# Hybrid transformer block: gated delta rule, convolution branch, gated merges, MLP

A Trainium2 kernel in raw Bass, and a series of changes to it. Each change is traced through the code, then its result is given.

The kernel runs a whole block over 1152 rows (1024 prompt rows and eight 16-row streams) as a chain of phases, each with its own semaphores and an `nc.Block` in which every engine has its own instruction list. Most large matmuls go through `product`, which takes each operand as a rounded part `hi` and a remainder `lo` and sums three matmuls per tile into PSUM; the DMA queue loads weights, the scalar engine rounds them and the vector engine forms the remainder. `delta` works through 128-row chunks, refining the blocks `ti` and `tt` level by level in PSUM banks 0 to 2, and `merge` adds two gated projections into `mixed`. SBUF is laid out by hand with `at`, so `rows` and `mixed` share the bytes at `self.mem.h` at different times. Inside a block of this kernel only `then_inc` and `wait_ge` pairs order the engines, and apart from matmuls, which complete in program order, two dependent instructions of one engine need such a pair or an explicit drain too.

## The inputs

The reference program's inputs, by name, type and shape:

~~~text
x_prompt: float32 [1, 1024, 1024]
x_sample: float32 [8, 16, 1024]
state_conv_a: float32 [1, 8, 2, 512]
state_conv_qkv: float32 [1, 8, 3, 1536]
state_delta: float32 [1, 8, 4, 128, 128]
norm1_g: float32 [1, 1024]
w_in: float32 [1, 1024, 5640]
conv_a_w: float32 [1, 3, 512]
w_a_out: float32 [1, 512, 1024]
conv_qkv_w: float32 [1, 4, 1536]
a_log: float32 [1, 4]
dt_bias: float32 [1, 4]
onorm_g: float32 [1, 128]
w_b_out: float32 [1, 512, 1024]
w_o: float32 [1, 1024, 1024]
norm2_g: float32 [1, 1024]
w_up: float32 [1, 1024, 4096]
w_down: float32 [1, 4096, 1024]
final_g: float32 [1024]
~~~

## The kernel

This version passes the check below. Parts that the changes do not touch are left out, as marked.

~~~python
from contextlib import ExitStack
import numpy as np
import concourse.bass as bass
from concourse import mybir
ACT = mybir.ActivationFunctionType
ALU = mybir.AluOpType
F32 = mybir.dt.float32
F32R = mybir.dt.float32r
P = 128
D = 1024
KD = D // P
ROWS_P, STREAMS, SLEN = 1024, 8, 16
ROWS = ROWS_P + STREAMS * SLEN
RT = ROWS // P
NT = 3
NW = ROWS // NT
WA = 512
TA = WA // P
H = 4
WQKV = 1536
TQ = WQKV // P
COL_QKV, COL_Z, COL_BA = 3 * WA, 3 * WA + WQKV, 3 * WA + WQKV + 512
COL_GA = COL_BA + 2 * H
COL_GB = COL_GA + D
FF = 4096
FC = 512
NFC = FF // FC
EPS = 1e-6
LEVELS = 7
LEVELS_S = 4
NEG = -1.0e30
C_ID, C_ONE, C_INC, C_NEG, C_STR, C_BLK, C_LEV = 0, 128, 256, 512, 768, 1024, 1152
C_SEQ = C_LEV + LEVELS * P
C_END = C_SEQ + STREAMS
V_G1, V_G2, V_CQ, V_CA, V_ON = 0, KD, 2 * KD, 2 * KD + 4 * TQ, 2 * KD + 4 * TQ + 3 * TA
V_END = V_ON + 1
# ... lines 37 to 67 left out
def build(nc, x_prompt, x_sample, state_conv_a, state_conv_qkv, state_delta, norm1_g, w_in, conv_a_w,
# ... lines 69 to 72 left out
    def at(name, shape, dt, offset):
        n_names[0] += 1
        return nc.alloc_sbuf_tensor_at(f"{name}_{n_names[0]}", shape, dt, offset=offset)
    with ExitStack() as stack:
        ps = stack.enter_context(nc.psum_tensor("ps", [P, 8, 512], F32))
# ... lines 78 to 92 left out
        rows = at("rows", [P, RT, D], F32, mem.h)
        qkv = at("qkv", [P, 3 * H, ROWS], F32, mem.q)
        ident = con[:, C_ID:C_ID + P]
        ones = con[:, C_ONE:C_ONE + P]
        b = Builder(nc, stack, ps, at, mem, con, vec, ba, stat, half, hist_q, hist_a, xn_hi, xn_lo,
                    rows, qkv, ident, ones)
        b.setup(table, norm1_g, norm2_g, conv_qkv_w, conv_a_w, onorm_g, state_conv_qkv, state_conv_a,
                x_prompt, x_sample)
        b.norm(V_G1)
        b.project_qkv(w_in)
        b.states_out(4, TQ, p_conv_qkv, s_conv_qkv)
        b.delta(a_log, dt_bias, state_delta, p_delta, s_delta)
        b.recycle()
        b.gate_o(w_in)
        b.merge("b", w_in, w_b_out)
        b.branch_a(w_in)
        b.states_out(3, TA, p_conv_a, s_conv_a)
        b.merge("a", w_in, w_a_out)
        b.recycle()
        b.residual(w_o, x_prompt, x_sample)
        b.norm(V_G2)
        b.mlp(w_up, w_down)
        b.final(final_g, y_prompt, y_sample)
class Builder:
    def __init__(self, nc, stack, ps, at, mem, con, vec, ba, stat, half, hist_q, hist_a, xn_hi, xn_lo,
                 rows, qkv, ident, ones):
        self.nc, self.stack, self.ps, self.at, self.mem = nc, stack, ps, at, mem
        self.con, self.vec, self.ba, self.stat, self.half = con, vec, ba, stat, half
        self.hist_q, self.hist_a, self.xn_hi, self.xn_lo = hist_q, hist_a, xn_hi, xn_lo
        self.rows, self.qkv, self.ident, self.ones = rows, qkv, ident, ones
        self.n_sems, self.live = 0, []
    def sems(self, *names):
        self.n_sems += 1
        made = [self.nc.alloc_semaphore(name=f"{n}_{self.n_sems}") for n in names]
        self.live += made
        return made
    def recycle(self):
        self.nc.clear_and_free_semaphores(self.live)
        self.live = []
        self.nc.all_engine_barrier()
    def three(self, s):
        return self.ps[:, 3 * s:3 * s + 3, 0:NW]
    def product(self, out_set, k_tiles, w_hi, w_lo, x_hi, x_lo):
        nc = self.nc
        for g in range(NT):
            rows = slice(g * NW, (g + 1) * NW)
            for k in range(k_tiles):
                for n, (w, x) in enumerate(((w_hi, x_hi), (w_hi, x_lo), (w_lo, x_hi))):
                    last = nc.tensor.matmul(self.ps[:, 3 * out_set + g, 0:NW], w(k), x[:, k, rows],
                                            start=(k == 0 and n == 0), stop=(k == k_tiles - 1 and n == 2))
        return last
    def setup(self, table, norm1_g, norm2_g, conv_qkv_w, conv_a_w, onorm_g, state_conv_qkv,
              state_conv_a, x_prompt, x_sample):
        nc, ps = self.nc, self.ps
        vrow = self.at("vrow", [V_END, P], F32, self.mem.t)
        qrow = self.at("qrow", [STREAMS * 3, WQKV], F32, self.mem.q)
        arow = self.at("arow", [STREAMS * 2, WA], F32, self.mem.k)
        loaded, x_in, turned, moved, half_set = self.sems("loaded", "x_in", "turned", "moved", "half_set")
        with nc.Block() as block:
            @block.sync
            def _(sp):
                sp.dma_start(self.con[:, :], table[:, :]).then_inc(loaded, 16)
                for col, src in ((V_G1, norm1_g.rearrange("l (f p) -> (l f) p", p=P)),
                                 (V_G2, norm2_g.rearrange("l (f p) -> (l f) p", p=P)),
                                 (V_CQ, conv_qkv_w.rearrange("l w (f p) -> (l w f) p", p=P)),
                                 (V_CA, conv_a_w.rearrange("l w (f p) -> (l w f) p", p=P)),
                                 (V_ON, onorm_g)):
                    sp.dma_start(vrow[col:col + src.shape[0], :], src).then_inc(loaded, 16)
                sp.dma_start(qrow[:, :], state_conv_qkv.rearrange("l s t c -> (l s t) c")).then_inc(loaded, 16)
                sp.dma_start(arow[:, :], state_conv_a.rearrange("l s t c -> (l s t) c")).then_inc(loaded, 16)
                sp.dma_start(self.rows[:, 0:RT - 1, :],
                             x_prompt[0].rearrange("(r p) d -> p r d", p=P)).then_inc(x_in, 16)
                sp.dma_start(self.rows[:, RT - 1, :], x_sample.rearrange("s t d -> (s t) d")).then_inc(x_in, 16)
                sp.wait_ge(x_in, 32)
            @block.tensor
            def _(pe):
                pe.wait_ge(loaded, 16 * 8)
                nc.tensor.transpose(ps[:, 0, 0:V_END], vrow[:, :], self.con[0:V_END, C_ID:C_ID + V_END])
                for f in range(TQ):
                    nc.tensor.transpose(ps[:, 1, f * 24:f * 24 + 24], qrow[:, f * P:(f + 1) * P],
                                        self.con[0:24, C_ID:C_ID + 24])
                for f in range(TA):
                    last = nc.tensor.transpose(ps[:, 2, f * 16:f * 16 + 16], arow[:, f * P:(f + 1) * P],
                                               self.con[0:16, C_ID:C_ID + 16])
                last.then_inc(turned, 1)
            @block.vector
            def _(dve):
                nc.vector.memset(self.half[:, 0:44], -0.5).then_inc(half_set, 1)
                nc.vector.memset(self.half[:, 44:80], 0.5).then_inc(half_set, 1)
                dve.wait_ge(turned, 1)
                nc.vector.tensor_copy(self.vec[:, :], ps[:, 0, 0:V_END]).then_inc(moved, 1)
                nc.vector.tensor_copy(self.hist_q[:, :, :],
                                      ps[:, 1, 0:TQ * 24].rearrange("p (f t) -> p f t", t=24)).then_inc(moved, 1)
                nc.vector.tensor_copy(self.hist_a[:, :, :],
                                      ps[:, 2, 0:TA * 16].rearrange("p (f t) -> p f t", t=16)).then_inc(moved, 1)
# ... lines 188 to 242 left out
    def ring(self, slots, raw_at, split_at):
        raw = self.at("w_raw", [P, slots, 1024], F32, raw_at)
        hi = self.at("w_hi", [P, slots, 1024], F32R, split_at)
        lo = self.at("w_lo", [P, slots, 1024], F32R, split_at + slots * 4096)
        return raw, hi, lo
# ... lines 248 to 252 left out
    def project_qkv(self, w_in):
        nc, ps = self.nc, self.ps
        L, S0 = padded(4)
        A = L - 3
# ... lines 257 to 269 left out
        STEPS = 7
# ... lines 271 to 387 left out
    def states_out(self, width, tiles, prompt_out, sample_out):
        nc, ps = self.nc, self.ps
        n = width - 1
        m = n * (1 + STREAMS)
        back = self.at("state_rows", [m, tiles * P], F32, self.mem.t)
        turned, copied, stored = self.sems("turned", "copied", "stored")
        per = 4
        with nc.Block() as block:
            @block.tensor
            def _(pe):
                for f in range(tiles):
                    last = nc.tensor.transpose(ps[0:m, f // per, f % per * P:(f % per + 1) * P],
                                               self.tail[:, f, 0:m], self.ident)
                last.then_inc(turned, 1)
            @block.vector
            def _(dve):
                dve.wait_ge(turned, 1)
                nc.vector.tensor_copy(back[:, :].rearrange("p (b c) -> p b c", c=per * P),
                                      ps[0:m, 0:tiles // per, 0:per * P]).then_inc(copied, 1)
            @block.sync
            def _(sp):
                sp.wait_ge(copied, 1)
                sp.dma_start(prompt_out.rearrange("l b t c -> (l b t) c"), back[0:n, :]).then_inc(stored, 16)
                sp.dma_start(sample_out.rearrange("l s t c -> (l s t) c"), back[n:m, :]).then_inc(stored, 16)
                sp.wait_ge(stored, 32)
    def delta(self, a_log, dt_bias, state_delta, p_delta, s_delta):
# ... lines 414 to 438 left out
            def _(sp):
                sp.dma_start(alog[:, :], a_log.to_broadcast([P, H])).then_inc(loaded, 16)
                sp.dma_start(dtb[:, :], dt_bias.to_broadcast([P, H])).then_inc(loaded, 16)
# ... lines 442 to 520 left out
                nc.tensor.matmul(ps[:, 2, 0:H * (RT - 1)], self.ones, gp, start=True, stop=True)
                nc.tensor.matmul(ps[:, 2, H * (RT - 1):H * RT], con[:, C_BLK:C_BLK + P], gs, start=True, stop=True)
                nc.tensor.matmul(ps[:, 3, 0:STREAMS * H], self.ones, gseq[:, :, :].rearrange("p s c -> p (s c)"),
                                 start=True, stop=True).then_inc(pe_done, 1)
        B_KK, B_PP, B_GB, B_KR = 0, 1, 2, 3
        bank = lambda n: ps[:, n, :].rearrange("p (h c) -> p h c", c=P)
        def chunks(lo_chunk, hi_chunk, kind):
            levels = LEVELS_S if kind else LEVELS
            (staged, grown, dec_done, exp_done, strict, masked, prod1, prod2, ft_done, inputs, qg_done, t_init, lx, ly, lt,
             lc, lcd, wk_done, nwk_done, u_done, w_done, o_done, o_out, s_done, s_decayed, s_out, s_zero, stored) = self.sems(
                "staged", "grown", "dec_done", "exp_done", "strict", "masked", "prod1", "prod2", "ft_done", "inputs",
                "qg_done", "t_init", "level_x", "level_y", "level_t", "level_copied_a", "level_copied_d", "wk_done",
                "nwk_done", "u_done", "w_done", "o_done", "o_out", "s_done", "s_decayed", "s_out", "s_zero", "stored")
# ... lines 534 to 538 left out
            if kind:
                nwx = at("nwx", [P, STREAMS, P], F32, self.mem.t)
                wx = at("wx", [P, STREAMS, P], F32, self.mem.t + 4096)
                s_all = at("s_all", [P, H, STREAMS, P], F32, t[0])
                s_in, nwx_done, wx_done = self.sems("s_in", "nwx_done", "wx_done")
                heads = range(H)
            def loop(eng, body):
                if hi_chunk - lo_chunk == 1:
                    body(0, lo_chunk)
                else:
                    with eng.Fori(0, hi_chunk - lo_chunk) as i:
                        body(i, i + lo_chunk)
            def part(which, n):
                return qkv[:, which * H:(which + 1) * H, bass.ds(n * P, P)]
            with nc.Block() as block:
                if kind:
                    @block.sync
# ... lines 556 to 564 left out
                else:
                    @block.sync
                    def _(sp):
                        sp.wait_ge(s_out, hi_chunk - lo_chunk)
                        sp.dma_start(p_delta[0, 0].rearrange("h k v -> k h v"), state[:, :, :]).then_inc(stored, 16)
                        sp.wait_ge(stored, 16)
                @block.gpsimd
                def _(pool):
                    if kind:
                        nc.gpsimd.memset(nwx[:, :, :], 0.0).then_inc(s_zero, 1)
                    else:
                        nc.gpsimd.memset(state[:, :, :], 0.0).then_inc(s_zero, 1)
                    def body(i, n):
                        if not kind:
                            pool.wait_ge(s_done, i)
                        nc.gpsimd.tensor_copy(kst[:, :, :], part(1, n)).then_inc(staged, 1)
                        nc.gpsimd.tensor_copy(qst[:, :, :], part(0, n)).then_inc(staged, 1)
                        nc.gpsimd.tensor_copy(vst[:, :, :], part(2, n)).then_inc(staged, 1)
                        nc.gpsimd.tensor_tensor(ug[:, :, :], tri[:, None, :].to_broadcast([P, H, P]),
                                                v["g"][:, bass.ds(n, 1), :].rearrange("p r (h o) -> p (r h) o", o=1)
                                                .to_broadcast([P, H, P]), ALU.mult).then_inc(grown, 1)
                        pool.wait_ge(dec_done, 2 * i + 1)
                        nc.gpsimd.tensor_tensor(dif[:, :, :], dif[:, :, :], neg, ALU.add).then_inc(masked, 1)
                        pool.wait_ge(exp_done, 2 * i + 2)
                        nc.gpsimd.tensor_tensor(dstr[:, :, :], dec[:, :, :], stri, ALU.mult).then_inc(strict, 1)
                        nc.gpsimd.tensor_tensor(qg[:, :, :], qst[:, :, :], egb[:, :, :], ALU.mult).then_inc(qg_done, 1)
                        pool.wait_ge(ft_done, 2 * i + 1)
                        nc.gpsimd.tensor_tensor(ft[:, :, :], idb, ft[:, :, :], ALU.subtract).then_inc(ft_done, 1)
                        if not kind:
                            pool.wait_ge(o_done, i + 1)
                            pool.wait_ge(s_zero, 1)
                            nc.gpsimd.tensor_tensor(state[:, :, :], state[:, :, :],
                                                    v["egl"][:, bass.ds(n, 1), :].rearrange("p r (h o) -> p (r h) o", o=1)
                                                    .to_broadcast([P, H, P]), ALU.mult).then_inc(s_decayed, 1)
                    loop(pool, body)
                @block.scalar
                def _(act):
                    def body(i, n):
                        act.wait_ge(prod1, 3 * i + 1)
                        act.wait_ge(dec_done, 2 * i + 1)
                        nc.scalar.activation(egb[:, :, :], bank(B_GB), ACT.Exp).then_inc(exp_done, 1)
                        act.wait_ge(masked, i + 1)
                        nc.scalar.activation(dec[:, :, :], dif[:, :, :], ACT.Exp).then_inc(exp_done, 1)
                        for l in range(levels):
                            act.wait_ge(lt, levels * i + l + 1)
                            nc.scalar.copy(ti[:, :, :], bank(B_PP)).then_inc(lc, 1)
                        act.wait_ge(wk_done, i + 1)
                        nc.scalar.activation(nwk[:, :, :], bank(B_KR), ACT.Copy, scale=-1.0).then_inc(nwk_done, 1)
                        act.wait_ge(o_done, i + 1)
                        nc.scalar.copy(part(0, n), bank(B_PP)).then_inc(o_out, 1)
                    loop(act, body)
                @block.vector
                def _(dve):
                    def per_row(name, n):
                        return v[name][:, bass.ds(n, 1), :].rearrange("p r (h o) -> p (r h) o", o=1).to_broadcast([P, H, P])
                    def body(i, n):
                        tensor = nc.vector.tensor_tensor
                        dve.wait_ge(prod1, 3 * i + 1)
                        tensor(dif[:, :, :], bank(B_GB), per_row("gc", n), ALU.subtract).then_inc(dec_done, 1)
                        nc.vector.tensor_copy(ti[:, :, :], idb).then_inc(t_init, 1)
                        nc.vector.tensor_copy(tt[:, :, :], idb).then_inc(t_init, 1)
                        dve.wait_ge(prod1, 3 * i + 2)
                        tensor(kp[:, :, :], bank(B_KR), per_row("eg", n), ALU.mult).then_inc(inputs, 1)
                        tensor(kt[:, :, :], bank(B_KR), per_row("ekt", n), ALU.mult).then_inc(inputs, 1)
                        dve.wait_ge(strict, i + 1)
                        tensor(ft[:, :, :], bank(B_KK), dstr[:, :, :], ALU.mult).then_inc(prod2, 1)
                        dve.wait_ge(prod2, i + 1)
                        tensor(ft[:, :, :], ft[:, :, :], per_row("sigma", n), ALU.mult).then_inc(ft_done, 1)
                        tensor(pt[:, :, :], bank(B_PP), dec[:, :, :], ALU.mult).then_inc(dec_done, 1)
                        dve.wait_ge(prod1, 3 * i + 3)
                        tensor(vp[:, :, :], bank(B_GB), per_row("vr", n), ALU.mult).then_inc(inputs, 1)
                        for l in range(levels):
                            lev = con[:, None, C_LEV + l * P:C_LEV + (l + 1) * P].to_broadcast([P, H, P])
                            dve.wait_ge(lx, levels * i + l + 1)
                            tensor(yy[:, :, :], bank(B_KK), lev, ALU.mult).then_inc(ly, 1)
                            dve.wait_ge(lt, levels * i + l + 1)
                            nc.vector.tensor_copy(tt[:, :, :], bank(B_GB)).then_inc(lcd, 1)
                        if not kind:
                            dve.wait_ge(u_done, i + 1)
                            tensor(ww[:, :, :], bank(B_KK), per_row("sigma", n), ALU.mult).then_inc(w_done, 1)
                            dve.wait_ge(s_done, i + 1)
                            dve.wait_ge(s_decayed, i + 1)
                            tensor(state[:, :, :], bank(B_GB), state[:, :, :], ALU.add).then_inc(s_out, 1)
                        else:
                            dve.wait_ge(nwk_done, 1)
                            dve.wait_ge(s_zero, 1)
                            for h in heads:
                                if h:
                                    dve.wait_ge(u_done, h)
                                diag = nwx[:, :, :].rearrange("p s c -> p (s c)")
                                for s in range(STREAMS):
                                    ins = nc.vector.tensor_copy(nwx[:, s, s * SLEN:(s + 1) * SLEN],
                                                                nwk[:, h, s * SLEN:(s + 1) * SLEN])
                                    ins.then_inc(nwx_done, 1)
                            dve.wait_ge(u_done, H)
                            tensor(ww[:, :, :], bank(B_KK), per_row("sigma", n), ALU.mult).then_inc(w_done, 1)
                            dve.wait_ge(w_done, 1)
                            for h in heads:
                                if h:
                                    dve.wait_ge(s_done, h)
                                tensor(wx[:, :, :], ww[:, h, None, :].to_broadcast([P, STREAMS, P]),
                                       con[:, C_SEQ:C_END, None].to_broadcast([P, STREAMS, P]), ALU.mult
                                       ).then_inc(wx_done, 1)
                                dve.wait_ge(o_done, 1)
                                if h:
                                    dve.wait_ge(s_out, 2 * h)
                                tensor(s_all[:, h, :, :], s_all[:, h, :, :],
                                       egls[:, :, h:h + 1].to_broadcast([P, STREAMS, P]), ALU.mult).then_inc(s_decayed, 1)
                                dve.wait_ge(s_decayed, h + 1)
                                dve.wait_ge(s_done, h + 1)
                                for x in range(2):
                                    tensor(s_all[:, h, 4 * x:4 * x + 4, :], s_all[:, h, 4 * x:4 * x + 4, :],
                                           bank(4 + x), ALU.add).then_inc(s_out, 1)
                    loop(dve, body)
                @block.tensor
                def _(pe):
                    def body(i, n):
                        mm = nc.tensor.matmul
                        if not kind:
                            pe.wait_ge(o_out, i)
                            pe.wait_ge(s_out, i)
                        pe.wait_ge(grown, i + 1)
                        mm(ps[:, B_GB, :], self.ones, ug[:, :, :].rearrange("p h c -> p (h c)"),
                           start=True, stop=True).then_inc(prod1, 1)
                        pe.wait_ge(staged, 3 * i + 3)
# ... lines 690 to 703 left out
                        for l in range(levels):
                            if l:
                                pe.wait_ge(lc, levels * i + l)
                            for h in range(H):
                                last = mm(bank(B_KK)[:, h, :], ft[:, h, :], ti[:, h, :], start=True, stop=True)
                            last.then_inc(lx, 1)
                            if l:
                                pe.wait_ge(lcd, levels * i + l)
                            pe.wait_ge(ly, levels * i + l + 1)
                            for h in range(H):
                                mm(bank(B_PP)[:, h, :], tt[:, h, :], yy[:, h, :], start=True, stop=True)
                                last = mm(bank(B_GB)[:, h, :], yy[:, h, :], tt[:, h, :], start=True, stop=True)
                            last.then_inc(lt, 1)
                        pe.wait_ge(lcd, levels * i + levels)
                        for h in range(H):
                            last = mm(bank(B_KR)[:, h, :], kp[:, h, :], tt[:, h, :], start=True, stop=True)
                        last.then_inc(wk_done, 1)
                        pe.wait_ge(lc, levels * i + levels)
                        if not kind:
                            pe.wait_ge(s_zero, 1)
                            pe.wait_ge(nwk_done, i + 1)
                            for h in range(H):
                                mm(bank(B_KK)[:, h, :], tt[:, h, :], vp[:, h, :], start=True, stop=False)
                                last = mm(bank(B_KK)[:, h, :], nwk[:, h, :], state[:, h, :], start=False, stop=True)
# ... lines 728 to 816 left out
    def gate_o(self, w_in):
# ... lines 818 to 829 left out
        with nc.Block() as block:
# ... lines 831 to 838 left out
            def _(act):
                for u in range(H + 1):
# ... lines 841 to 845 left out
                    if u:
# ... lines 847 to 851 left out
                        act.wait_ge(z_free, f + 1)
                        nc.scalar.activation(self.y_hi[:, f, :], gated[:, :], ACT.Copy, scale=0.5).then_inc(y_hi_done, 1)
            @block.vector
            def _(dve):
# ... lines 856 to 882 left out
    def merge(self, branch, w_in, w_out):
# ... lines 884 to 886 left out
        spare = self.mem.q if first else self.mem.v
        raw = self.at("g_raw", [P, 3, 1024], F32, spare)
        hi = self.at("g_hi", [P, 3, 1024], F32R, self.mem.t)
        lo = self.at("g_lo", [P, 3, 1024], F32R, self.mem.t + 12288)
        th = self.at("th_g", [P, ROWS], F32, spare + 12288)
        prod = self.at("gated_y", [P, ROWS], F32, self.mem.t + 24576)
        if first:
            self.mixed = self.at("mixed", [P, KD, ROWS], F32, self.mem.h)
        mixed = self.mixed
        raw_ready = self.sems("raw_ready0", "raw_ready1", "raw_ready2")
        hi_done = self.sems("hi_done0", "hi_done1", "hi_done2")
        lo_done = self.sems("lo_done0", "lo_done1", "lo_done2")
        gate_done, y_done, tanh_done, merged, gated = self.sems("gate_done", "y_done", "tanh_done", "merged", "gated")
        cols = w_in[0].rearrange("(k p) c -> p k c", p=P)
        outs = w_out[0].rearrange("(k p) c -> p k c", p=P)
        wide = lambda a: a.rearrange("p (g r) -> p g r", r=NW)
        N = KD // 2
        later = lambda i: not (isinstance(i, int) and i == 0)
        with nc.Block() as block:
# ... lines 906 to 946 left out
            def _(dve):
# ... lines 948 to 950 left out
                def gate(m):
                    dve.wait_ge(tanh_done, m + 1)
                    dve.wait_ge(y_done, m + 1)
                    out = mixed[:, bass.ds(m, 1), :].rearrange("p f (g r) -> p (f g) r", r=NW)
                    if first:
                        nc.vector.scalar_tensor_tensor(out, wide(th[:, :]), 1.0, self.three(0), ALU.add, ALU.mult
                                                       ).then_inc(merged, 1)
                    else:
                        dve.wait_ge(gated, m)
                        nc.vector.scalar_tensor_tensor(wide(prod[:, :]), wide(th[:, :]), 1.0, self.three(0),
                                                       ALU.add, ALU.mult).then_inc(merged, 1)
                        dve.wait_ge(merged, m + 1)
                        nc.vector.tensor_tensor(out, out, wide(prod[:, :]), ALU.add).then_inc(gated, 1)
                rest(0, 0)
                rest(0, 2)
# ... lines 966 to 975 left out
            def _(pe):
                def pair(i):
                    for s in range(2):
                        pe.wait_ge(lo_done[s], i + 1)
                        if later(i) or s:
                            pe.wait_ge(tanh_done, 2 * i + s)
                        self.product(1, KD, lambda k: hi[:, s, k * P:(k + 1) * P],
                                     lambda k: lo[:, s, k * P:(k + 1) * P], self.xn_hi, self.xn_lo
                                     ).then_inc(gate_done, 1)
                        pe.wait_ge(lo_done[2], i + 1)
                        if later(i) or s:
                            pe.wait_ge(merged, 2 * i + s)
                        self.product(0, 4, lambda k: hi[:, 2, (2 * k + s) * P:(2 * k + s + 1) * P],
                                     lambda k: lo[:, 2, (2 * k + s) * P:(2 * k + s + 1) * P], self.y_hi, self.y_lo
                                     ).then_inc(y_done, 1)
# ... lines 991 to 993 left out
    def branch_a(self, w_in):
        nc, ps = self.nc, self.ps
        L, S0 = padded(3)
        A = L - 2
# ... lines 998 to 1010 left out
        U = 3 * TA
        COLS = (WA, 2 * WA, 0)
        STEPS = 6
# ... lines 1014 to 1024 left out
        with nc.Block() as block:
# ... lines 1026 to 1034 left out
            def _(act):
                for u in range(U + 1):
# ... lines 1037 to 1048 left out
                    if u and u % 3 == 0:
                        f = u // 3 - 1
                        act.wait_ge(out, 3 * f + 3)
                        nc.scalar.copy(self.y_hi[:, f, :], gated[:, :]).then_inc(y_hi_done, 1)
            @block.vector
            def _(dve):
                nc.vector.memset(pre[:, 0:2], 0.0).then_inc(cleared, 1)
                dve.wait_ge(cleared, 1)
                for u in range(U + 1):
# ... lines 1058 to 1061 left out
                    if u and u % 3 == 2:
# ... lines 1063 to 1070 left out
                        tap = [self.vec[:, V_CA + w * TA + f:V_CA + w * TA + f + 1] for w in range(3)]
                        nc.vector.tensor_scalar(acc[:, 0:A], pre[:, 0:A], tap[0], None, ALU.mult).then_inc(conv, 1)
                        for w in range(1, 3):
                            dve.wait_ge(conv, STEPS * f + 1 + w)
# ... lines 1075 to 1089 left out
            def _(pe):
                for u in range(U):
                    pe.wait_ge(lo_done, u + 1)
                    if u >= 2:
                        f, kind = (u - 2) // 3, (u - 2) % 3
                        pe.wait_ge((c_out, u_in, out)[kind], (f + 1, 3 * f + 3, 3 * f + 3)[kind])
                    self.product(u % 2, KD, lambda k: hi[:, u % 2, k * P:(k + 1) * P],
                                 lambda k: lo[:, u % 2, k * P:(k + 1) * P], self.xn_hi, self.xn_lo
                                 ).then_inc(projected, 1)
    def residual(self, w_o, x_prompt, x_sample):
        nc, ps = self.nc, self.ps
        mixed = self.mixed
        raw, hi, lo = self.ring(4, self.mem.v, self.mem.v + 16384)
        XB = 3
        x_buf = self.at("x_buf", [P, XB, 512], F32, self.mem.q)
        raw_ready = self.sems(*(f"raw_ready{s}" for s in range(4)))
        x_in = self.sems(*(f"x_in{s}" for s in range(XB)))
        mix_hi, mix_lo, hi_done, lo_done, tile_done, added = self.sems(
            "mix_hi", "mix_lo", "hi_done", "lo_done", "tile_done", "added")
        cols = w_o[0].rearrange("(u k p) c -> p u k c", p=P, k=2)
        with nc.Block() as block:
            @block.sync
            def _(sp):
                xs = 0
                def load_x(j):
                    half, r = divmod(j, RT)
                    if j >= XB:
                        sp.wait_ge(added, j - XB + 1)
                    src = x_prompt[0, r * P:(r + 1) * P] if r < RT - 1 else x_sample.rearrange("s t d -> (s t) d")
                    sp.dma_start(x_buf[:, j % XB, :], src[:, half * 512:(half + 1) * 512]).then_inc(x_in[j % XB], 16)
# ... lines 1120 to 1130 left out
            def _(act):
                for f in range(KD):
                    nc.scalar.activation(self.xn_hi[:, f, :], mixed[:, f, :], ACT.Copy, scale=0.5).then_inc(mix_hi, 1)
                    if f % 2:
                        act.wait_ge(raw_ready[f // 2], 16)
# ... lines 1136 to 1141 left out
            def _(dve):
                for f in range(KD):
# ... lines 1144 to 1147 left out
                    if f % 2:
                        dve.wait_ge(hi_done, f // 2 + 1)
                        self.take_lo(raw, hi, lo, f // 2, lo_done)
                dve.wait_ge(mix_lo, KD)
                for j in range(2 * RT):
                    half, r = divmod(j, RT)
                    dve.wait_ge(tile_done, j + 1)
                    dve.wait_ge(x_in[j % XB], 16 * (j // XB) + 16)
                    nc.vector.tensor_tensor(self.rows[:, r, half * 512:(half + 1) * 512], ps[:, j % 6, :],
                                            x_buf[:, j % XB, :], ALU.add).then_inc(added, 1)
                    if j == RT - 1:
                        for u in range(4, 8):
# ... lines 1160 to 1162 left out
            def _(pe):
                pe.wait_ge(mix_lo, KD)
                for half in range(2):
                    pe.wait_ge(lo_done, 4 * half + 4)
                    for r in range(RT):
                        j = half * RT + r
                        if j >= 6:
                            pe.wait_ge(added, j - 5)
                        for k in range(KD):
                            w = slice(k % 2 * 512, k % 2 * 512 + 512)
# ... lines 1173 to 1176 left out
    def mlp(self, w_up, w_down):
# ... lines 1178 to 1184 left out
        hi_done, lo_done, up_done, relu_done, squared, a_hi_done, a_lo_done, down_done, added = self.sems(
            "hi_done", "lo_done", "up_done", "relu_done", "squared", "a_hi_done",
            "a_lo_done", "down_done", "added")
        up = w_up[0].rearrange("(k p) c -> p k c", p=P)
        down = w_down[0].rearrange("(c k p) d -> p (c k) d", p=P, k=4)
        wide = lambda a: a.rearrange("p (g r) -> p g r", r=NW)
        static = lambda c: isinstance(c, int)
        with nc.Block() as block:
            @block.sync
            def _(sp):
                def load(c, u):
                    s = u % 4
                    if not (static(c) and c == 0 and u < 4):
                        sp.wait_ge(lo_done, 8 * c + (u - 3))
                    if u < 4:
                        dst = raw[:, s, :].rearrange("p (k c) -> p k c", c=P)
                        src = up[:, :, bass.ds(c * FC + u * P, P)]
                    else:
                        dst = raw[:, s, :].rearrange("p (k c) -> p k c", c=512)
# ... lines 1204 to 1212 left out
            def _(act):
                def split(c, u):
                    s = u % 4
                    act.wait_ge(raw_ready[s], 32 * c + (16 + 16 * (u // 4)))
                    if u >= 4:
                        act.wait_ge(up_done, 4 * c + (u - 3))
                    elif not (static(c) and c == 0):
                        act.wait_ge(down_done, 2 * RT * (c - 1) + (RT if u < 2 else 2 * RT))
                    self.round_hi(raw, hi, s, hi_done)
                def relu(c, j):
                    act.wait_ge(up_done, 4 * c + (j + 1))
                    act.wait_ge(a_lo_done, 4 * c + j)
                    nc.scalar.activation(wide(act_t[:, :]), self.three(j % 2), ACT.Relu).then_inc(relu_done, 1)
                def round_act(c, j):
                    act.wait_ge(squared, 4 * c + (j + 1))
                    nc.scalar.copy(a_hi[:, j, :], act_t[:, :]).then_inc(a_hi_done, 1)
                def chunk(c, last):
                    for j in range(4):
                        relu(c, j)
                        split(c, 4 + j)
                        round_act(c, j)
                    if not last:
                        for u in range(4):
                            split(c + 1, u)
                for u in range(4):
                    split(0, u)
                with act.Fori(0, NFC - 1) as c:
                    chunk(c, False)
                chunk(NFC - 1, True)
            @block.vector
            def _(dve):
                def rest(c, u):
                    dve.wait_ge(hi_done, 8 * c + (u + 1))
                    self.take_lo(raw, hi, lo, u % 4, lo_done)
                def add(c, n):
                    half, r = divmod(n, RT)
                    out = self.rows[:, r, half * 512:(half + 1) * 512]
                    dve.wait_ge(down_done, 2 * RT * c + (n + 1))
                    nc.vector.tensor_tensor(out, ps[:, 6 + n % 2, :], out, ALU.add).then_inc(added, 1)
                def chunk(c, last):
                    for j in range(4):
                        dve.wait_ge(relu_done, 4 * c + (j + 1))
                        nc.vector.tensor_tensor(act_t[:, :], act_t[:, :], act_t[:, :], ALU.mult).then_inc(squared, 1)
                        rest(c, 4 + j)
                        dve.wait_ge(a_hi_done, 4 * c + (j + 1))
                        nc.vector.tensor_tensor(a_lo[:, j, :], act_t[:, :], a_hi[:, j, :].bitcast(F32), ALU.subtract
                                                ).then_inc(a_lo_done, 1)
                    for n in range(2 * RT):
                        add(c, n)
                        if not last and n in (RT - 1, 2 * RT - 1):
                            rest(c + 1, 2 * (n // RT))
                            rest(c + 1, 2 * (n // RT) + 1)
# ... lines 1265 to 1270 left out
            def _(pe):
                def down_part(n, ks):
                    half, r = divmod(n, RT)
                    for k in ks:
                        s = 2 * half + k // 2
                        w = slice(k % 2 * 512, k % 2 * 512 + 512)
                        for m, (x, y) in enumerate(((a_hi, hi), (a_lo, hi), (a_hi, lo))):
                            last = nc.tensor.matmul(ps[:, 6 + n % 2, :], x[:, k, r * P:(r + 1) * P], y[:, s, w],
                                                    start=(k == 0 and m == 0), stop=(k == 3 and m == 2))
                    return last
                with pe.Fori(0, NFC) as c:
                    for j in range(4):
                        pe.wait_ge(lo_done, 8 * c + (j + 1))
                        if j >= 2:
                            pe.wait_ge(relu_done, 4 * c + (j - 1))
                        else:
                            pe.wait_ge(relu_done, 4 * c)
                        self.product(j % 2, KD, lambda k: hi[:, j, k * P:(k + 1) * P],
                                     lambda k: lo[:, j, k * P:(k + 1) * P], self.xn_hi, self.xn_lo).then_inc(up_done, 1)
                    for half in range(2):
                        pe.wait_ge(lo_done, 8 * c + (6 + 2 * half))
                        base = half * RT
                        if half == 0:
                            pe.wait_ge(a_lo_done, 4 * c + 3)
                            pe.wait_ge(added, 2 * RT * c)
                            down_part(0, range(3))
                            down_part(1, range(3))
                            pe.wait_ge(a_lo_done, 4 * c + 4)
                            down_part(0, range(3, 4)).then_inc(down_done, 1)
                            down_part(1, range(3, 4)).then_inc(down_done, 1)
                        for r in range(2 if half == 0 else 0, RT):
                            n = base + r
                            pe.wait_ge(added, 2 * RT * c + (n - 1))
                            down_part(n, range(4)).then_inc(down_done, 1)
    def final(self, final_g, y_prompt, y_sample):
        nc, stat = self.nc, self.stat
        gain = self.at("gain", [P, D], F32, self.mem.xn)
        junk = self.at("junk_f", [P, D], F32, self.mem.xn + 4096)
        out = self.at("out", [P, RT, D], F32, self.mem.xn + 8192)
        loaded, squared, mean, rooted, done, stored = self.sems("loaded", "squared", "mean", "rooted", "normed", "stored")
        with nc.Block() as block:
            @block.sync
            def _(sp):
                sp.dma_start(gain[:, :], final_g[None, :].to_broadcast([P, D])).then_inc(loaded, 16)
                for r in range(RT):
                    sp.wait_ge(done, r + 1)
                    dst = y_prompt[0, r * P:(r + 1) * P] if r < RT - 1 else y_sample.rearrange("s t d -> (s t) d")
                    sp.dma_start(dst, out[:, r, :]).then_inc(stored, 16)
                sp.wait_ge(stored, 16 * RT)
            @block.scalar
            def _(act):
                for r in range(RT):
                    if r:
                        act.wait_ge(squared, r)
                    nc.scalar.activation(junk[:, :], self.rows[:, r, :], ACT.Square,
                                         accum_out=stat[:, 0, r:r + 1]).then_inc(squared, 1)
            @block.gpsimd
            def _(pool):
                for r in range(RT):
                    pool.wait_ge(mean, r + 1)
                    nc.gpsimd.tensor_tensor(stat[:, 2, r:r + 1], stat[:, 1, r:r + 1], self.half[:, 0:1],
                                            ALU.pow).then_inc(rooted, 1)
            @block.vector
            def _(dve):
                dve.wait_ge(loaded, 16)
                for r in range(RT + 1):
                    if r < RT:
                        dve.wait_ge(squared, r + 1)
                        nc.vector.tensor_scalar(stat[:, 1, r:r + 1], stat[:, 0, r:r + 1], 1.0 / D, EPS,
                                                ALU.mult, ALU.add).then_inc(mean, 1)
                    if r:
                        dve.wait_ge(rooted, r)
                        nc.vector.scalar_tensor_tensor(out[:, r - 1, :], self.rows[:, r - 1, :], stat[:, 2, r - 1:r],
                                                       gain[:, :], ALU.mult, ALU.mult).then_inc(done, 1)
_INS = ["x_prompt", "x_sample", "state_conv_a", "state_conv_qkv", "state_delta", "norm1_g", "w_in", "conv_a_w",
        "w_a_out", "conv_qkv_w", "a_log", "dt_bias", "onorm_g", "w_b_out", "w_o", "norm2_g", "w_up", "w_down",
        "final_g"]
_OUTS = [(1, ROWS_P, D), (STREAMS, SLEN, D), (1, 1, 2, WA), (1, 1, 3, WQKV), (1, 1, H, P, P),
         (1, STREAMS, 2, WA), (1, STREAMS, 3, WQKV), (1, STREAMS, H, P, P)]
def kernel(**inputs):
# ... lines 1351 to 1359 left out
    for name, a in arrays.items():
        args.append(nc.dram_tensor(name, a.shape, _mybir.dt.from_np(a.dtype), kind="ExternalInput").ap())
    for i, shape in enumerate(_OUTS):
        args.append(nc.dram_tensor(f"out_{i}", shape, _mybir.dt.float32, kind="ExternalOutput").ap())
# ... lines 1364 to 1367 left out
~~~

## The check

Each version is built for the chip and then run in the instruction-level simulator with its race detector on. The run must end, and the outputs must be finite and agree with the reference within bounds. A version can fail by a data race (a PSUM bank conflict among them), a semaphore race, a deadlock, NaN or inf, wrong values, a read of memory that it has not written, or a refusal by the build. The simulator fills memory that was never written with NaN and refuses most reads of bytes that still belong to an earlier tile.

## Change 1, to the kernel above

~~~diff
--- before.py
+++ after.py
@@ -1098,7 +1098,7 @@
                                  ).then_inc(projected, 1)
     def residual(self, w_o, x_prompt, x_sample):
         nc, ps = self.nc, self.ps
-        mixed = self.mixed
+        mixed = self.at("mixed_in", [P, KD, ROWS], F32, self.mem.h)
         raw, hi, lo = self.ring(4, self.mem.v, self.mem.v + 16384)
         XB = 3
         x_buf = self.at("x_buf", [P, XB, 512], F32, self.mem.q)
~~~

In `residual`, `mixed` no longer refers to `self.mixed` from `merge` but to a new tensor `mixed_in`, declared with the same shape and type at `self.mem.h`. Two things are to be checked: whether reads of `mixed_in` are accepted as reads of the bytes that `merge` wrote through `mixed`, and whether every read of `mixed_in` is ordered before `residual` writes `rows` over those bytes.

In the kernel, `merge` allocates `self.mixed` once, under `if first:`, and both calls write it through `out`. It takes 8 x 1152 x 4 = 36864 bytes per partition. `mixed_in` covers the same 36864 bytes as a fresh tensor. The scalar engine's first instruction in `residual`, at f = 0, is `nc.scalar.activation(self.xn_hi[:, f, :], mixed[:, f, :], ACT.Copy, scale=0.5)`, a read through the new name. The last write of those bytes was `nc.vector.tensor_tensor(out, out, wide(prod[:, :]), ALU.add)` through `mixed`, so they still belong to that earlier tensor, and the check refuses the read.

`rows` also takes 9 x 1024 x 4 = 36864 bytes at `mem.h`. The vector engine reaches its first write of `self.rows` only behind `dve.wait_ge(mix_lo, KD)` and `dve.wait_ge(tile_done, j + 1)`, and the tensor engine starts behind `mix_lo` at 8 too. The new name leaves that order as it was.

The read at f = 0 comes ahead of all this. On a chip both names are one address and the values would be right; only the simulator's ownership rule is broken.

Verdict: it reads memory that it has not written, or goes out of bounds.

Result: the version read memory that it had not written, or went out of bounds.

~~~text
RuntimeError: Attempt to read data for sbuf tensor mixed_in_112_5307 (id: 117) accessed memory that's potentially conflicting with
  - mixed_95_2933 (line 75, 
~~~

## Change 2, to the kernel above

~~~diff
--- before.py
+++ after.py
@@ -96,23 +96,25 @@
         ones = con[:, C_ONE:C_ONE + P]
         b = Builder(nc, stack, ps, at, mem, con, vec, ba, stat, half, hist_q, hist_a, xn_hi, xn_lo,
                     rows, qkv, ident, ones)
-        b.setup(table, norm1_g, norm2_g, conv_qkv_w, conv_a_w, onorm_g, state_conv_qkv, state_conv_a,
-                x_prompt, x_sample)
-        b.norm(V_G1)
-        b.project_qkv(w_in)
-        b.states_out(4, TQ, p_conv_qkv, s_conv_qkv)
-        b.delta(a_log, dt_bias, state_delta, p_delta, s_delta)
-        b.recycle()
-        b.gate_o(w_in)
-        b.merge("b", w_in, w_b_out)
-        b.branch_a(w_in)
-        b.states_out(3, TA, p_conv_a, s_conv_a)
-        b.merge("a", w_in, w_a_out)
-        b.recycle()
-        b.residual(w_o, x_prompt, x_sample)
-        b.norm(V_G2)
-        b.mlp(w_up, w_down)
-        b.final(final_g, y_prompt, y_sample)
+        phases = (
+            lambda: b.setup(table, norm1_g, norm2_g, conv_qkv_w, conv_a_w, onorm_g, state_conv_qkv, state_conv_a, x_prompt, x_sample),
+            lambda: b.norm(V_G1),
+            lambda: b.project_qkv(w_in),
+            lambda: b.states_out(4, TQ, p_conv_qkv, s_conv_qkv),
+            lambda: b.delta(a_log, dt_bias, state_delta, p_delta, s_delta),
+            lambda: b.gate_o(w_in),
+            lambda: b.merge("b", w_in, w_b_out),
+            lambda: b.branch_a(w_in),
+            lambda: b.states_out(3, TA, p_conv_a, s_conv_a),
+            lambda: b.merge("a", w_in, w_a_out),
+            lambda: b.residual(w_o, x_prompt, x_sample),
+            lambda: b.norm(V_G2),
+            lambda: b.mlp(w_up, w_down),
+            lambda: b.final(final_g, y_prompt, y_sample),
+        )
+        for phase in phases:
+            with ExitStack() as b.stack:
+                phase()
 class Builder:
     def __init__(self, nc, stack, ps, at, mem, con, vec, ba, stat, half, hist_q, hist_a, xn_hi, xn_lo,
                  rows, qkv, ident, ones):
@@ -120,16 +122,10 @@
         self.con, self.vec, self.ba, self.stat, self.half = con, vec, ba, stat, half
         self.hist_q, self.hist_a, self.xn_hi, self.xn_lo = hist_q, hist_a, xn_hi, xn_lo
         self.rows, self.qkv, self.ident, self.ones = rows, qkv, ident, ones
-        self.n_sems, self.live = 0, []
+        self.n_sems = 0
     def sems(self, *names):
         self.n_sems += 1
-        made = [self.nc.alloc_semaphore(name=f"{n}_{self.n_sems}") for n in names]
-        self.live += made
-        return made
-    def recycle(self):
-        self.nc.clear_and_free_semaphores(self.live)
-        self.live = []
-        self.nc.all_engine_barrier()
+        return [self.stack.enter_context(self.nc.semaphore(f"{n}_{self.n_sems}")) for n in names]
     def three(self, s):
         return self.ps[:, 3 * s:3 * s + 3, 0:NW]
     def product(self, out_set, k_tiles, w_hi, w_lo, x_hi, x_lo):
@@ -956,7 +952,6 @@
                         nc.vector.scalar_tensor_tensor(out, wide(th[:, :]), 1.0, self.three(0), ALU.add, ALU.mult
                                                        ).then_inc(merged, 1)
                     else:
-                        dve.wait_ge(gated, m)
                         nc.vector.scalar_tensor_tensor(wide(prod[:, :]), wide(th[:, :]), 1.0, self.three(0),
                                                        ALU.add, ALU.mult).then_inc(merged, 1)
                         dve.wait_ge(merged, m + 1)
~~~

Each phase now takes its semaphores from its own `ExitStack`, replacing `alloc_semaphore` and `recycle`, and `merge` loses its wait on `gated`. Two things are to be checked: whether a semaphore released at the end of one phase is zero and idle on all engines when a later phase takes it, and whether `prod` is overwritten only after the previous `tensor_tensor` has read it.

`sems` enters each semaphore on `self.stack`, which `with ExitStack() as b.stack` rebinds for one phase. A phase uses its semaphores inside `with nc.Block()`, and that block has closed when the stack unwinds. Take every semaphore of `merge` as starting at zero and idle; the second place is then judged on its counts alone.

`prod` is a single buffer. In `merge("a")`, `gate(0)` writes it with `scalar_tensor_tensor`, which brings `merged` to 1, and then reads it with `tensor_tensor`, which brings `gated` to 1. `gate(1)` writes `prod` again behind `tanh_done` at 2 and `y_done` at 2. The tensor engine gives the second `y_done` after `pe.wait_ge(merged, 2 * i + s)` with i = 0, s = 1, so it has seen `merged` at 1. That increment belongs to the `scalar_tensor_tensor`, one instruction ahead of the reader.

The chain therefore stops one vector instruction short of the `tensor_tensor`. The Trainium skill's page "VectorE: DVE Perf Modes" calls the gap after a vector op a start-to-start gap, not a data-visibility fence. The write of `prod` is unordered against that read.

Verdict: it fails with a data race.

Result: the version failed with a data race.

~~~text
RaceCondition: Single-core race (core 0)
WRITE(gated_y_111_4669) without proper synchronization with prior op READ(gated_y_111_4669) which is DVE instruction #591, but this WRITE is only synchronized with DVE instructions through #590.
Prior Instruction I-4752 : DVE TensorTensor wait:S[merged_23]>=1 out=[dt.float32@mixed_95_2920_set:[[9216, 128], [1, 1152]]] in=[dt.float32@mixed_95_2920_set:[[9216, 128], [1, 1152]], dt.float32@gated_y_111_4669_set:[[1152, 128], [1, 1152]]] op=AluOpType.add  update:S[gated_23]++1
[cut]
~~~

## Change 3, to the kernel above

~~~diff
--- before.py
+++ after.py
@@ -96,23 +96,25 @@
         ones = con[:, C_ONE:C_ONE + P]
         b = Builder(nc, stack, ps, at, mem, con, vec, ba, stat, half, hist_q, hist_a, xn_hi, xn_lo,
                     rows, qkv, ident, ones)
-        b.setup(table, norm1_g, norm2_g, conv_qkv_w, conv_a_w, onorm_g, state_conv_qkv, state_conv_a,
-                x_prompt, x_sample)
-        b.norm(V_G1)
-        b.project_qkv(w_in)
-        b.states_out(4, TQ, p_conv_qkv, s_conv_qkv)
-        b.delta(a_log, dt_bias, state_delta, p_delta, s_delta)
-        b.recycle()
-        b.gate_o(w_in)
-        b.merge("b", w_in, w_b_out)
-        b.branch_a(w_in)
-        b.states_out(3, TA, p_conv_a, s_conv_a)
-        b.merge("a", w_in, w_a_out)
-        b.recycle()
-        b.residual(w_o, x_prompt, x_sample)
-        b.norm(V_G2)
-        b.mlp(w_up, w_down)
-        b.final(final_g, y_prompt, y_sample)
+        phases = (
+            lambda: b.setup(table, norm1_g, norm2_g, conv_qkv_w, conv_a_w, onorm_g, state_conv_qkv, state_conv_a, x_prompt, x_sample),
+            lambda: b.norm(V_G1),
+            lambda: b.project_qkv(w_in),
+            lambda: b.states_out(4, TQ, p_conv_qkv, s_conv_qkv),
+            lambda: b.delta(a_log, dt_bias, state_delta, p_delta, s_delta),
+            lambda: b.gate_o(w_in),
+            lambda: b.merge("b", w_in, w_b_out),
+            lambda: b.branch_a(w_in),
+            lambda: b.states_out(3, TA, p_conv_a, s_conv_a),
+            lambda: b.merge("a", w_in, w_a_out),
+            lambda: b.residual(w_o, x_prompt, x_sample),
+            lambda: b.norm(V_G2),
+            lambda: b.mlp(w_up, w_down),
+            lambda: b.final(final_g, y_prompt, y_sample),
+        )
+        for phase in phases:
+            with ExitStack() as b.stack:
+                phase()
 class Builder:
     def __init__(self, nc, stack, ps, at, mem, con, vec, ba, stat, half, hist_q, hist_a, xn_hi, xn_lo,
                  rows, qkv, ident, ones):
@@ -120,16 +122,10 @@
         self.con, self.vec, self.ba, self.stat, self.half = con, vec, ba, stat, half
         self.hist_q, self.hist_a, self.xn_hi, self.xn_lo = hist_q, hist_a, xn_hi, xn_lo
         self.rows, self.qkv, self.ident, self.ones = rows, qkv, ident, ones
-        self.n_sems, self.live = 0, []
+        self.n_sems = 0
     def sems(self, *names):
         self.n_sems += 1
-        made = [self.nc.alloc_semaphore(name=f"{n}_{self.n_sems}") for n in names]
-        self.live += made
-        return made
-    def recycle(self):
-        self.nc.clear_and_free_semaphores(self.live)
-        self.live = []
-        self.nc.all_engine_barrier()
+        return [self.stack.enter_context(self.nc.semaphore(f"{n}_{self.n_sems}")) for n in names]
     def three(self, s):
         return self.ps[:, 3 * s:3 * s + 3, 0:NW]
     def product(self, out_set, k_tiles, w_hi, w_lo, x_hi, x_lo):
@@ -890,9 +886,7 @@
         lo = self.at("g_lo", [P, 3, 1024], F32R, self.mem.t + 12288)
         th = self.at("th_g", [P, ROWS], F32, spare + 12288)
         prod = self.at("gated_y", [P, ROWS], F32, self.mem.t + 24576)
-        if first:
-            self.mixed = self.at("mixed", [P, KD, ROWS], F32, self.mem.h)
-        mixed = self.mixed
+        mixed = self.at("mixed", [P, KD, ROWS], F32, self.mem.h)
         raw_ready = self.sems("raw_ready0", "raw_ready1", "raw_ready2")
         hi_done = self.sems("hi_done0", "hi_done1", "hi_done2")
         lo_done = self.sems("lo_done0", "lo_done1", "lo_done2")
@@ -956,7 +950,6 @@
                         nc.vector.scalar_tensor_tensor(out, wide(th[:, :]), 1.0, self.three(0), ALU.add, ALU.mult
                                                        ).then_inc(merged, 1)
                     else:
-                        dve.wait_ge(gated, m)
                         nc.vector.scalar_tensor_tensor(wide(prod[:, :]), wide(th[:, :]), 1.0, self.three(0),
                                                        ALU.add, ALU.mult).then_inc(merged, 1)
                         dve.wait_ge(merged, m + 1)
@@ -1098,7 +1091,7 @@
                                  ).then_inc(projected, 1)
     def residual(self, w_o, x_prompt, x_sample):
         nc, ps = self.nc, self.ps
-        mixed = self.mixed
+        mixed = self.at("mixed_in", [P, KD, ROWS], F32, self.mem.h)
         raw, hi, lo = self.ring(4, self.mem.v, self.mem.v + 16384)
         XB = 3
         x_buf = self.at("x_buf", [P, XB, 512], F32, self.mem.q)
~~~

Semaphores become scoped to a phase by `ExitStack`, both `merge` calls and `residual` declare their own tensor at `self.mem.h`, and the wait on `gated` goes. Two things are to be checked: whether the second `merge` and `residual` may read bytes written through an earlier `mixed`, and whether each semaphore a phase takes starts at zero with no engine still using it.

`self.at("mixed", ...)` now runs in each `merge` call, so there are two tensors over the same bytes at `self.mem.h`. `merge("b")` fills its own through `out`. `merge("a")` takes the `else` branch: at m = 0 the `scalar_tensor_tensor` writes `prod`, `dve.wait_ge(merged, m + 1)` passes at 1, and `nc.vector.tensor_tensor(out, out, wide(prod[:, :]), ALU.add)` takes `out` as its first source. That `out` is a slice of the second tensor, whose first write is this very instruction's result. The bytes were last written through the first tensor and still belong to it, so the read is refused. `mixed_in` in `residual` has the same fault, one phase later.

The semaphores are entered on the stack that `with ExitStack() as b.stack` binds for the phase, and the phase's blocks have closed when it unwinds. They play no part in the read above.

Without the wait on `gated`, `gate(1)` also rewrites `prod` unordered against the `tensor_tensor` of `gate(0)`. That needs m = 1, and the read at m = 0 comes first. On a chip both tensors are one address, so the refused read itself would find what `merge("b")` wrote; the refusal is the simulator's rule.

Verdict: it reads memory that it has not written, or goes out of bounds.

Result: the version read memory that it had not written, or went out of bounds.

~~~text
RuntimeError: Attempt to read data for sbuf tensor mixed_112_4670 (id: 117) accessed memory that's potentially conflicting with
  - mixed_95_2920 (line 75, 
~~~

## Change 4, to the kernel above

~~~diff
--- before.py
+++ after.py
@@ -542,11 +542,11 @@
                 s_all = at("s_all", [P, H, STREAMS, P], F32, t[0])
                 s_in, nwx_done, wx_done = self.sems("s_in", "nwx_done", "wx_done")
                 heads = range(H)
+            later = lambda i: not (isinstance(i, int) and i == 0)
             def loop(eng, body):
-                if hi_chunk - lo_chunk == 1:
-                    body(0, lo_chunk)
-                else:
-                    with eng.Fori(0, hi_chunk - lo_chunk) as i:
+                body(0, lo_chunk)
+                if hi_chunk - lo_chunk > 1:
+                    with eng.Fori(1, hi_chunk - lo_chunk) as i:
                         body(i, i + lo_chunk)
             def part(which, n):
                 return qkv[:, which * H:(which + 1) * H, bass.ds(n * P, P)]
@@ -575,7 +575,7 @@
                     else:
                         nc.gpsimd.memset(state[:, :, :], 0.0).then_inc(s_zero, 1)
                     def body(i, n):
-                        if not kind:
+                        if later(i):
                             pool.wait_ge(s_done, i)
                         nc.gpsimd.tensor_copy(kst[:, :, :], part(1, n)).then_inc(staged, 1)
                         nc.gpsimd.tensor_copy(qst[:, :, :], part(0, n)).then_inc(staged, 1)
@@ -680,7 +680,7 @@
                 def _(pe):
                     def body(i, n):
                         mm = nc.tensor.matmul
-                        if not kind:
+                        if later(i):
                             pe.wait_ge(o_out, i)
                             pe.wait_ge(s_out, i)
                         pe.wait_ge(grown, i + 1)
@@ -1188,13 +1188,13 @@
         up = w_up[0].rearrange("(k p) c -> p k c", p=P)
         down = w_down[0].rearrange("(c k p) d -> p (c k) d", p=P, k=4)
         wide = lambda a: a.rearrange("p (g r) -> p g r", r=NW)
-        static = lambda c: isinstance(c, int)
+        later = lambda c: not (isinstance(c, int) and c == 0)
         with nc.Block() as block:
             @block.sync
             def _(sp):
                 def load(c, u):
                     s = u % 4
-                    if not (static(c) and c == 0 and u < 4):
+                    if later(c) or u >= 4:
                         sp.wait_ge(lo_done, 8 * c + (u - 3))
                     if u < 4:
                         dst = raw[:, s, :].rearrange("p (k c) -> p k c", c=P)
@@ -1216,12 +1216,13 @@
                     act.wait_ge(raw_ready[s], 32 * c + (16 + 16 * (u // 4)))
                     if u >= 4:
                         act.wait_ge(up_done, 4 * c + (u - 3))
-                    elif not (static(c) and c == 0):
+                    elif later(c):
                         act.wait_ge(down_done, 2 * RT * (c - 1) + (RT if u < 2 else 2 * RT))
                     self.round_hi(raw, hi, s, hi_done)
                 def relu(c, j):
                     act.wait_ge(up_done, 4 * c + (j + 1))
-                    act.wait_ge(a_lo_done, 4 * c + j)
+                    if later(c) or j:
+                        act.wait_ge(a_lo_done, 4 * c + j)
                     nc.scalar.activation(wide(act_t[:, :]), self.three(j % 2), ACT.Relu).then_inc(relu_done, 1)
                 def round_act(c, j):
                     act.wait_ge(squared, 4 * c + (j + 1))
@@ -1236,7 +1237,8 @@
                             split(c + 1, u)
                 for u in range(4):
                     split(0, u)
-                with act.Fori(0, NFC - 1) as c:
+                chunk(0, False)
+                with act.Fori(1, NFC - 1) as c:
                     chunk(c, False)
                 chunk(NFC - 1, True)
             @block.vector
@@ -1278,13 +1280,13 @@
                             last = nc.tensor.matmul(ps[:, 6 + n % 2, :], x[:, k, r * P:(r + 1) * P], y[:, s, w],
                                                     start=(k == 0 and m == 0), stop=(k == 3 and m == 2))
                     return last
-                with pe.Fori(0, NFC) as c:
+                def chunk(c):
                     for j in range(4):
                         pe.wait_ge(lo_done, 8 * c + (j + 1))
                         if j >= 2:
                             pe.wait_ge(relu_done, 4 * c + (j - 1))
-                        else:
-                            pe.wait_ge(relu_done, 4 * c)
+                        elif later(c):
+                            pe.wait_ge(relu_done, 4 * c + (j - 1))
                         self.product(j % 2, KD, lambda k: hi[:, j, k * P:(k + 1) * P],
                                      lambda k: lo[:, j, k * P:(k + 1) * P], self.xn_hi, self.xn_lo).then_inc(up_done, 1)
                     for half in range(2):
@@ -1292,7 +1294,8 @@
                         base = half * RT
                         if half == 0:
                             pe.wait_ge(a_lo_done, 4 * c + 3)
-                            pe.wait_ge(added, 2 * RT * c)
+                            if later(c):
+                                pe.wait_ge(added, 2 * RT * c)
                             down_part(0, range(3))
                             down_part(1, range(3))
                             pe.wait_ge(a_lo_done, 4 * c + 4)
@@ -1302,6 +1305,9 @@
                             n = base + r
                             pe.wait_ge(added, 2 * RT * c + (n - 1))
                             down_part(n, range(4)).then_inc(down_done, 1)
+                chunk(0)
+                with pe.Fori(1, NFC) as c:
+                    chunk(c)
     def final(self, final_g, y_prompt, y_sample):
         nc, stat = self.nc, self.stat
         gain = self.at("gain", [P, D], F32, self.mem.xn)
~~~

First iterations of the `chunks` loops and of the scalar and tensor loops in `mlp` are peeled, `later` guards several waits, and one `relu_done` threshold changes. Two things are to be checked: whether `relu_done` at `4 * c + (j - 1)` covers the last read of PSUM set `j % 2` for `j` below 2, and whether every wait skipped at index 0 guards nothing used earlier in its block.

PSUM set `j % 2` is read by `relu(c, j)`, which adds one to `relu_done`, four per chunk. When the tensor engine starts `product` at j = 0 of chunk c, the last reader of set 0 is `relu(c - 1, 2)`, increment 4(c - 1) + 3 = 4c - 1. At j = 1 the last reader of set 1 is `relu(c - 1, 3)`, increment 4c. Both equal `4 * c + (j - 1)`. At c = 0 neither set has an earlier reader in the block.

The waits dropped at index 0 all had threshold 0: `s_done`, `o_out` and `s_out` at `i`, `a_lo_done` at `4 * c + j` with j = 0, `relu_done` at `4 * c`, `added` at `2 * RT * c`. A count that starts at zero meets them at once, so they held nothing. `later(c) or u >= 4` is the old condition rewritten, and `split(1, u)` still waits for `down_done` at 9 or 18.

`later` is true for a loop register, so every looped trip keeps its waits. Trips are 1 + 6 + 1 = 8 chunks on the scalar engine, 1 + 7 = 8 on the tensor engine, and `hi_chunk - lo_chunk` bodies in `loop`.

Verdict: it passes the check.

Result: the version passed the check.

## Change 5, on top of change 4

~~~diff
--- before.py
+++ after.py
@@ -524,6 +524,8 @@
                                  start=True, stop=True).then_inc(pe_done, 1)
         B_KK, B_PP, B_GB, B_KR = 0, 1, 2, 3
         bank = lambda n: ps[:, n, :].rearrange("p (h c) -> p h c", c=P)
+        pair_bank = lambda n, g: ps[:, 4 * g + n, 0:2 * P].rearrange("p (h c) -> p h c", c=P)
+        pair = lambda a, g: a[:, 2 * g:2 * g + 2, :]
         def chunks(lo_chunk, hi_chunk, kind):
             levels = LEVELS_S if kind else LEVELS
             (staged, grown, dec_done, exp_done, strict, masked, prod1, prod2, ft_done, inputs, qg_done, t_init, lx, ly, lt,
@@ -605,9 +607,10 @@
                         nc.scalar.activation(egb[:, :, :], bank(B_GB), ACT.Exp).then_inc(exp_done, 1)
                         act.wait_ge(masked, i + 1)
                         nc.scalar.activation(dec[:, :, :], dif[:, :, :], ACT.Exp).then_inc(exp_done, 1)
-                        for l in range(levels):
-                            act.wait_ge(lt, levels * i + l + 1)
-                            nc.scalar.copy(ti[:, :, :], bank(B_PP)).then_inc(lc, 1)
+                        for l in range(levels - 1):
+                            for g in range(2):
+                                act.wait_ge(lt, 2 * levels * i + (2 * l + g + 1))
+                                nc.scalar.copy(pair(ti, g), pair_bank(B_PP, g)).then_inc(lc, 1)
                         act.wait_ge(wk_done, i + 1)
                         nc.scalar.activation(nwk[:, :, :], bank(B_KR), ACT.Copy, scale=-1.0).then_inc(nwk_done, 1)
                         act.wait_ge(o_done, i + 1)
@@ -634,11 +637,13 @@
                         dve.wait_ge(prod1, 3 * i + 3)
                         tensor(vp[:, :, :], bank(B_GB), per_row("vr", n), ALU.mult).then_inc(inputs, 1)
                         for l in range(levels):
-                            lev = con[:, None, C_LEV + l * P:C_LEV + (l + 1) * P].to_broadcast([P, H, P])
-                            dve.wait_ge(lx, levels * i + l + 1)
-                            tensor(yy[:, :, :], bank(B_KK), lev, ALU.mult).then_inc(ly, 1)
-                            dve.wait_ge(lt, levels * i + l + 1)
-                            nc.vector.tensor_copy(tt[:, :, :], bank(B_GB)).then_inc(lcd, 1)
+                            lev = con[:, None, C_LEV + l * P:C_LEV + (l + 1) * P].to_broadcast([P, 2, P])
+                            for g in range(2):
+                                dve.wait_ge(lx, 2 * levels * i + (2 * l + g + 1))
+                                tensor(pair(yy, g), pair_bank(B_KK, g), lev, ALU.mult).then_inc(ly, 1)
+                            for g in range(2):
+                                dve.wait_ge(lt, 2 * levels * i + (2 * l + g + 1))
+                                nc.vector.tensor_copy(pair(tt, g), pair_bank(B_GB, g)).then_inc(lcd, 1)
                         if not kind:
                             dve.wait_ge(u_done, i + 1)
                             tensor(ww[:, :, :], bank(B_KK), per_row("sigma", n), ALU.mult).then_inc(w_done, 1)
@@ -718,7 +723,6 @@
                         for h in range(H):
                             last = mm(bank(B_KR)[:, h, :], kp[:, h, :], tt[:, h, :], start=True, stop=True)
                         last.then_inc(wk_done, 1)
-                        pe.wait_ge(lc, levels * i + levels)
                         if not kind:
                             pe.wait_ge(s_zero, 1)
                             pe.wait_ge(nwk_done, i + 1)
~~~

The scalar and vector level loops in `chunks` now work on head pairs through `pair_bank`, the last `ti` copy is dropped, and the tensor engine's final `lc` wait is removed. Two things are to be checked: whether the tensor engine's `lx` and `lt` increments and `lc` and `lcd` waits match the per-pair counts, and whether its level matmuls write the banks that `pair_bank` reads.

The tensor engine's level loop is that of the version it starts from: four heads, then one `last.then_inc(lx, 1)`, and one `lt` per level. The vector engine now waits for `lx` at `2 * levels * i + (2 * l + g + 1)`, which is 1 for g = 0 and 2 for g = 1 when i = l = 0. Level 0 supplies 1, so only `pair(yy, 0)`, heads 0 and 1, is written, and `ly` becomes 1. The second `lx` comes from level 1.

The level matmuls write all four heads into `bank(B_KK)`, which is bank 0. `pair_bank(B_KK, 0)` is the first 256 columns of bank 0, but `pair_bank(B_KK, 1)` is `ps[:, 4, 0:2 * P]`, away from heads 2 and 3.

Before that bank is read, the tensor engine passes `pe.wait_ge(ly, levels * i + l + 1)` at 1 and runs `mm(bank(B_PP)[:, h, :], tt[:, h, :], yy[:, h, :], start=True, stop=True)` for h = 0 to 3. At h = 2 it reads `yy` bytes with no write through `yy` before them. With seven levels, `lx` also ends at 7 against waits up to 14, a shortage met only later.

Verdict: it reads memory that it has not written, or goes out of bounds.

Result: the version read memory that it had not written, or went out of bounds.

~~~text
RuntimeError: Attempt to read data for sbuf tensor yy_76_1380 (id: 81) accessed memory that's potentially conflicting with
  - rows_10_58 (line 75, 
~~~

## Change 6, to the kernel above

~~~diff
--- before.py
+++ after.py
@@ -956,7 +956,6 @@
                         nc.vector.scalar_tensor_tensor(out, wide(th[:, :]), 1.0, self.three(0), ALU.add, ALU.mult
                                                        ).then_inc(merged, 1)
                     else:
-                        dve.wait_ge(gated, m)
                         nc.vector.scalar_tensor_tensor(wide(prod[:, :]), wide(th[:, :]), 1.0, self.three(0),
                                                        ALU.add, ALU.mult).then_inc(merged, 1)
                         dve.wait_ge(merged, m + 1)
@@ -1098,7 +1097,7 @@
                                  ).then_inc(projected, 1)
     def residual(self, w_o, x_prompt, x_sample):
         nc, ps = self.nc, self.ps
-        mixed = self.mixed
+        mixed = self.at("mixed_in", [P, KD, ROWS], F32, self.mem.h)
         raw, hi, lo = self.ring(4, self.mem.v, self.mem.v + 16384)
         XB = 3
         x_buf = self.at("x_buf", [P, XB, 512], F32, self.mem.q)
~~~

The vector engine's wait on `gated` before writing `prod` in `merge` is removed, and `residual` reads a new tensor `mixed_in` at `self.mem.h` in place of `self.mixed`. Two things are to be checked: whether each write of `prod` still follows the previous `tensor_tensor` that reads it, and whether `mixed_in` may read the bytes that `merge` wrote through `mixed`.

In `merge("a")`, `prod` is one buffer. `gate(0)` writes it with `scalar_tensor_tensor`, raising `merged` to 1, waits for that count, and reads it with `tensor_tensor`, raising `gated` to 1. `gate(1)` then needs `tanh_done` at 2 and `y_done` at 2 before it writes `prod` again. The second `y_done` follows `pe.wait_ge(merged, 2 * i + s)` with i = 0 and s = 1, so it carries `merged` at 1, the completion of the `scalar_tensor_tensor`. The reader of `prod` is the vector instruction after that one, and the chain does not reach it. Standing earlier in the vector queue is no completion: the Trainium skill's page "VectorE: DVE Perf Modes" says the gap between two vector ops is not a data-visibility fence. The second write of `prod` races with the first read.

`mixed_in` is a fresh tensor over the bytes that `merge` last wrote through `mixed`, and the scalar engine's `activation` at f = 0 reads it while those bytes belong to `mixed`. That is a second fault, but `residual` runs after `merge("a")`, so the unordered write of `prod` at m = 1 is met first.

Verdict: it fails with a data race.

Result: the version failed with a data race.

~~~text
RaceCondition: Single-core race (core 0)
WRITE(gated_y_111_4682) without proper synchronization with prior op READ(gated_y_111_4682) which is DVE instruction #591, but this WRITE is only synchronized with DVE instructions through #590.
Prior Instruction I-4765 : DVE TensorTensor wait:S[merged_23]>=1 out=[dt.float32@mixed_95_2933_set:[[9216, 128], [1, 1152]]] in=[dt.float32@mixed_95_2933_set:[[9216, 128], [1, 1152]], dt.float32@gated_y_111_4682_set:[[1152, 128], [1, 1152]]] op=AluOpType.add  update:S[gated_23]++1
[cut]
~~~
